# Transformer layers with feed-forward, stick-breaking, forgetting and memory attention

A Trainium2 kernel in Tile, and a series of changes to it. Each change is traced through the code, then its result is given.

Each layer of the kernel runs a feed-forward block, a mixing block with stick-breaking, forgetting and memory attention, and a second feed-forward block over 512 tokens of width 1024. Weights arrive by DMA into "raw" tiles and are split into a rounded and a remainder part, so that the PE forms a product from several F32R matmuls. A `Queue` of generator jobs emits the matmul work, and `weave` interleaves it in the code with the norm and attention chains up to a job limit. Norm sums lie in `acc` tiles that `rstd` overwrites with reciprocal roots, half of the tokens at a time. Tagged pools with few slots hold all tiles, and the framework derives the semaphores from the code order of reads and writes.

## The inputs

The reference program's inputs, by name, type and shape:

~~~text
x: float32 [1, 512, 1024]
mem: float32 [1, 256, 1024]
ffn1_pre_g: float32 [2, 1024]
ffn1_post_g: float32 [2, 1024]
ffn1_w_gate: float32 [2, 1024, 2816]
ffn1_w_up: float32 [2, 1024, 2816]
ffn1_w_down: float32 [2, 2816, 1024]
mix_pre_g: float32 [2, 1024]
mix_post_g: float32 [2, 1024]
w_in: float32 [2, 1024, 3592]
b_forget: float32 [2, 8]
mem_norm_g: float32 [1024]
w_mem_kv: float32 [2, 1024, 1024]
w_gate: float32 [2, 1024, 3072]
b_gate: float32 [2, 3072]
w_br_sb: float32 [2, 512, 1024]
w_br_fox: float32 [2, 512, 1024]
w_br_mem: float32 [2, 512, 1024]
w_out: float32 [2, 1024, 1024]
ffn2_pre_g: float32 [2, 1024]
ffn2_post_g: float32 [2, 1024]
ffn2_w_gate: float32 [2, 1024, 2816]
ffn2_w_up: float32 [2, 1024, 2816]
ffn2_w_down: float32 [2, 2816, 1024]
~~~

## The kernel

This version passes the check below. Parts that the changes do not touch are left out, as marked.

~~~python
import math
from contextlib import ExitStack
import concourse.bass as bass
import concourse.tile as tile
from concourse import mybir
from concourse.masks import make_identity
from concourse._compat import with_exitstack
F32 = mybir.dt.float32
F32R = mybir.dt.float32r
BF16 = mybir.dt.bfloat16
AF = mybir.ActivationFunctionType
ALU = mybir.AluOpType
AX = mybir.AxisListType
PSUM = bass.MemoryType.PSUM
P = 128
EPS = 1e-6
@with_exitstack
def kernel_body(
    ctx: ExitStack,
    tc: tile.TileContext,
    x: bass.AP,
    mem: bass.AP,
# ... lines 23 to 45 left out
):
    nc = tc.nc
    _, S, D = x.shape
    M = mem.shape[1]
    L = w_in.shape[0]
    NT = S // P
    ND = D // P
    MT = M // P
    HD = 64
    NP = 4
    NH = 8
    HEAD_ROWS = ((slice(0, HD), slice(HD, P), 0), (slice(HD, P), slice(0, HD), 1))
    NMH = 4
    FF_CHUNKS = (6, 8, 8)
    TRI = (0, 512, 896, 1152)
    TRIW = 1408
    QLO = (0, 128, 256, 256)
    cst = ctx.enter_context(tc.tile_pool(name="cst", bufs=1))
    sb = ctx.enter_context(tc.tile_pool(name="sb", bufs=1))
    ps = ctx.enter_context(tc.tile_pool(name="ps", bufs=1, space=PSUM))
    nc.scalar.preload_act_table_set("natural_log_exp_and_others")
    ident = cst.tile([P, P], F32, name="ident")
    make_identity(nc, ident)
    ident16 = cst.tile([P, P], BF16, name="ident16")
    mean_w = cst.tile([P, P], F32, name="mean_w")
    nc.vector.memset(mean_w[:], 1.0 / D)
    eps_t = cst.tile([P, 1], F32, name="eps_t")
    nc.vector.memset(eps_t[:], EPS)
    one_t = cst.tile([P, 1], F32, name="one_t")
    nc.vector.memset(one_t[:], 1.0)
    negones = cst.tile([P, P], F32R, name="negones")
    negtri = cst.tile([P, P], F32R, name="negtri")
    causal16 = cst.tile([P, P], BF16, name="causal16")
    strict16 = cst.tile([P, P], BF16, name="strict16")
    sel = cst.tile([104, NH], F32, name="sel")
    def tmp(name):
        return sb.tile([P, S], F32, tag="f32t", bufs=5, name=name)
    BUFS = {"u": 4, "v": 6, "q": 2, "k": 2, "o": 8, "tri": 2, "raw": 2, "rs": 1, "wh": 4, "wl": 4, "f": 4}
    def stile(shape, tag, name, dt=F32R):
        return sb.tile(shape, dt, tag=tag, bufs=BUFS[tag], name=name)
    def blk(tag, name):
        return stile([P, 2, S], tag, name)
    def pbank(tag, name):
        return ps.tile([P, S], F32, tag=tag, bufs=4, name=name)
    gain_srcs = (ffn1_pre_g, ffn1_post_g, mix_pre_g, mix_post_g, ffn2_pre_g, ffn2_post_g)
    LD = L * ND
    gains = cst.tile([P, 6, L, ND], F32, name="gains")
    memg = cst.tile([P, ND], F32, name="memg")
    nbgate = cst.tile([P, L, 3 * ND], F32, name="nbgate")
    bfor = cst.tile([104, L], F32, name="bfor")
    vec0 = cst.tile([LD, P], F32, name="vec0")
    nc.sync.dma_start(vec0[:], gain_srcs[0].rearrange("l (d p) -> (l d) p", p=P))
    def first_gain():
        pt = pbank("z", "vec0_t")
        nc.tensor.transpose(pt[:, 0:LD], vec0[:], ident[0:LD, 0:LD])
        nc.scalar.copy(gains[:, 0].rearrange("p l d -> p (l d)"), pt[:, 0:LD])
    def vectors():
        vecs, n = tmp("vecs"), 5 * LD + ND
        for i in range(1, 6):
            nc.gpsimd.dma_start(vecs[(i - 1) * LD:i * LD, 0:P], gain_srcs[i].rearrange("l (d p) -> (l d) p", p=P))
        nc.gpsimd.dma_start(vecs[5 * LD:n, 0:P], mem_norm_g.rearrange("(d p) -> d p", p=P))
        nc.gpsimd.dma_start(vecs[0:3 * LD, P:2 * P], b_gate.rearrange("l (d p) -> (l d) p", p=P))
        yield 0.0
        pt = pbank("z", "vecs_t")
        nc.tensor.transpose(pt[:, 0:n], vecs[0:n, 0:P], ident[0:n, 0:n])
        nc.tensor.transpose(pt[:, P:P + 3 * LD], vecs[0:3 * LD, P:2 * P], ident[0:3 * LD, 0:3 * LD])
        for i in range(1, 6):
            nc.scalar.mul(gains[:, i].rearrange("p l d -> p (l d)"), pt[:, (i - 1) * LD:i * LD],
                          0.5 if i in (1, 5) else 1.0)
        nc.scalar.copy(memg[:], pt[:, 5 * LD:n])
        nc.scalar.mul(nbgate[:].rearrange("p l d -> p (l d)"), pt[:, P:P + 3 * LD], -1.0)
        yield 0.2
    def more_constants():
        nc.vector.tensor_copy(ident16[:], ident[:])
        t0 = tmp("c0")
        nc.vector.memset(t0[:, :P], -1.0)
        nc.vector.tensor_copy(negones[:], t0[:, :P])
        nc.gpsimd.affine_select(out=t0[:, P:2 * P], in_=t0[:, :P], pattern=[[-1, P]], compare_op=ALU.is_ge,
                                fill=0.0, base=0, channel_multiplier=1)
        nc.vector.tensor_copy(negtri[:], t0[:, P:2 * P])
        nc.vector.memset(t0[:, 2 * P:3 * P], 0.0)
        nc.gpsimd.affine_select(out=t0[:, 3 * P:], in_=t0[:, 2 * P:3 * P], pattern=[[-1, P]], compare_op=ALU.is_ge,
                                fill=-1e30, base=0, channel_multiplier=1)
        nc.vector.tensor_copy(causal16[:], t0[:, 3 * P:])
        nc.gpsimd.affine_select(out=t0[:, 3 * P:], in_=t0[:, 2 * P:3 * P], pattern=[[1, P]], compare_op=ALU.is_gt,
                                fill=-1e30, base=0, channel_multiplier=-1)
        nc.vector.tensor_copy(strict16[:], t0[:, 3 * P:])
        t1 = tmp("c1")
        nc.vector.memset(t1[:104, :8], 0.0)
        for c in (0, 32, 64, 96):
            nc.vector.tensor_scalar(t1[c:c + 8, :8], ident[c:c + 8, c:c + 8], -1.0, None, ALU.mult)
        nc.vector.tensor_copy(sel[:], t1[:104, :8])
        nc.vector.memset(bfor[:], 0.0)
        with nc.allow_non_contiguous_dma(reason="small vectors"):
            for c in (0, 32, 64, 96):
                nc.gpsimd.dma_start(bfor[c:c + 8, :], b_forget.rearrange("l h -> h l"))
    HALVES = (slice(0, S // 2), slice(S // 2, S))
    FULL = slice(0, S)
    def halves_of(c):
        return [h for h in HALVES if c.start <= h.start < c.stop]
    def split(h_ap, l_ap, src, scale=None):
        if scale is None:
            nc.scalar.copy(h_ap, src)
            nc.vector.tensor_tensor(l_ap, src, h_ap.bitcast(F32), ALU.subtract)
        else:
            nc.scalar.activation(h_ap, src, AF.Copy, scale=scale)
            nc.vector.scalar_tensor_tensor(l_ap, src, scale, h_ap.bitcast(F32), ALU.mult, ALU.subtract)
# ... lines 153 to 156 left out
    def sigmoid_neg(t, z, bias):
        log1p_exp(t, z, bias=bias)
        nc.vector.scalar_tensor_tensor(t, z, bias, t, ALU.add, ALU.max)
        nc.scalar.activation(t, t, AF.Exp, scale=-1.0)
    def mm3(pt, lh, ll, rh, rl, start, stop, free=False):
        nc.tensor.matmul(pt, lh, rh, start=start, stop=False, skip_group_check=free)
        nc.tensor.matmul(pt, lh, rl, start=False, stop=False, skip_group_check=free)
        nc.tensor.matmul(pt, ll, rh, start=False, stop=stop, skip_group_check=free)
# ... lines 165 to 175 left out
    def pair_act(ts):
        return lambda k, c=FULL: (ts[k // 2][:, k % 2, 0, c], ts[k // 2][:, k % 2, 1, c])
    def list_act(ts):
        return lambda k, c=FULL: (ts[k][:, 0, c], ts[k][:, 1, c])
    PE_US = 1 / 2370.0
    class Unit:
        def __init__(self, src, k0, nk, c0, ncol, name, scale=None):
            self.tags = ("wh", "wl")
            self.src, self.k0, self.nk, self.c0, self.ncol, self.name, self.scale = src, k0, nk, c0, ncol, name, scale
            self.h = None
        def load(self):
            if self.h is not None:
                return
            shape = [P, self.nk, self.ncol]
            raw = stile(shape, "raw", "raw_" + self.name, F32)
            nc.sync.dma_start(raw[:], self.src[self.k0 * P:(self.k0 + self.nk) * P, self.c0:self.c0 + self.ncol]
                              .rearrange("(k p) c -> p k c", p=P))
            if isinstance(self.tags, str):
                both = stile([P, 2] + shape[1:], self.tags, "w_" + self.name)
                self.h, self.l = both[:, 0], both[:, 1]
            else:
                self.h = stile(shape, self.tags[0], "wh_" + self.name)[:]
                self.l = stile(shape, self.tags[1], "wl_" + self.name)[:]
            split(self.h, self.l, raw[:], scale=self.scale)
    def wpair(src, ktiles, c0, name, scale=None):
        return [Unit(src, k, min(4, ktiles - k), c0, 256, f"{name}_{k}", scale) for k in range(0, ktiles, 4)]
    class Queue:
        AHEAD = 4
        def __init__(self):
            self.jobs, self.at, self.gen, self.hold = [], 0, None, False
        def add(self, units, run):
            self.jobs.append((units, run))
            return len(self.jobs)
        def step(self, limit):
            while True:
                if self.gen is None:
# ... lines 212 to 222 left out
        def load_ahead(self, n=AHEAD):
            ahead, i = 0, self.at + 1
            while i < len(self.jobs) and ahead < n:
                for un in self.jobs[i][0]:
                    un.load()
                    ahead += 1
                i += 1
            self.hold = False
        def until(self, n):
            while self.step(n) is not None:
                pass
        def weave(self, chain, limit, later=None):
            t = 0.0
            for kind, us_ in chain:
                if kind == "pe":
                    t += us_
                    continue
                if kind == "open":
                    limit = later
                    continue
                if kind == "load":
                    self.load_ahead(us_)
                    continue
                ready = t + us_
                while t < ready:
                    dt = self.step(limit)
                    t = ready if dt is None else t + dt
    Q = Queue()
    def newton_rstd(r, nt, ms):
        nc.scalar.activation(r, ms, AF.Ln, bias=eps_t[:])
        nc.scalar.activation(r, r, AF.Exp, scale=-0.5)
        nc.vector.scalar_tensor_tensor(nt, ms, EPS, r, ALU.add, ALU.mult)
        nc.vector.scalar_tensor_tensor(nt, nt, -0.5, r, ALU.mult, ALU.mult)
        nc.vector.scalar_tensor_tensor(r, nt, 1.5, r, ALU.add, ALU.mult)
    class Norm:
        def __init__(self, name, tag=None):
            self.name, self.last = name, {}
            self.acc = stile([P, S], tag, "acc_" + name, F32) if tag else tmp("acc_" + name)
        def square(self, d, src, c):
            if d == 0:
                nc.scalar.square(self.acc[:, c], src)
                return
            sq = tmp(f"sq_{self.name}_{d}_{c.start}")
            nc.scalar.square(sq[:, c], src)
            self.accumulate(d, sq[:, c], c)
        def square2(self, i, src, c):
            n = c.stop - c.start
            sq = tmp(f"sq_{self.name}_{i}_{c.start}")
            s2 = sq[:, :2 * n].rearrange("p (e q) -> p e q", e=2)
            nc.scalar.square(s2, src)
            if i == 0:
                nc.gpsimd.tensor_tensor(self.acc[:, c], s2[:, 0], s2[:, 1], ALU.add)
            else:
                for e in range(2):
                    self.accumulate(2 * i + e, s2[:, e], c)
        def accumulate(self, d, sq, c):
            if d == ND - 1:
                self.last[c.start] = sq
            else:
                nc.gpsimd.tensor_tensor(self.acc[:, c], self.acc[:, c], sq, ALU.add)
        def rstd(self, c):
            pt = pbank("z", f"ms_{self.name}_{c.start}")
            nc.tensor.matmul(pt[:, c], mean_w[:], self.acc[:, c], start=True, stop=False)
            nc.tensor.matmul(pt[:, c], mean_w[:], self.last[c.start], start=False, stop=True)
            r = self.acc[:, c]
            newton_rstd(r, tmp(f"nt_{self.name}_{c.start}")[:, c], pt[:, c])
            return r.unsqueeze(1).broadcast_to([P, 2, c.stop - c.start])
    hT = []
    hsave = nc.dram_tensor("hsave", (ND // 2, P, 2, S), F32, kind="Internal").ap()
    def new_h(name):
        hT[:] = [stile([P, 2, S], "o", f"h{name}_{i}", F32) for i in range(ND // 2)]
    def new_f(name):
        return [stile([P, 2, S], "f", f"{name}_{i}", F32) for i in range(ND // 2)]
    class Sub:
        def __init__(self, name, g_post, g_pre, deferred=False):
            self.name, self.g_post, self.g_pre, self.deferred = name, g_post, g_pre, deferred
            self.us, self.turned = [], {}
        def begin(self):
            self.fs, self.nrm = new_f("f" + self.name), Norm("f" + self.name)
        def gained(self, d, c):
            f = self.fs[d // 2][:, d % 2]
            for h in halves_of(c):
                self.nrm.square(d, f[:, h], h)
            nc.scalar.activation(f[:, c], f[:, c], AF.Copy, scale=self.g_post[:, d:d + 1])
        def alloc(self):
            if not self.us:
                self.nxt = Norm("h" + self.name, "rs" if self.deferred else None)
                self.us = [stile([P, 2, 2, S], "u", f"us_{self.name}_{i}") for i in range(ND // 2)]
        def pre_h(self, i, c):
            for e in range(2):
                nc.scalar.activation(self.us[i][:, e, 0, c], hT[i][:, e, c], AF.Copy,
                                     scale=self.g_pre[:, 2 * i + e:2 * i + e + 1])
        def pre_l(self, i, c):
            for e in range(2):
                nc.vector.scalar_tensor_tensor(self.us[i][:, e, 1, c], hT[i][:, e, c],
                                               self.g_pre[:, 2 * i + e:2 * i + e + 1],
                                               self.us[i][:, e, 0, c].bitcast(F32), ALU.mult, ALU.subtract)
        def residual(self, c):
            r = self.nrm.rstd(c)
            yield ("pe", 0.9)
            yield ("wait", W_R0)
            if not self.deferred and c == HALVES[1]:
                self.nxt.rstd(HALVES[0])
                yield ("pe", 0.9)
            for i in range(ND // 2):
                f, h = self.fs[i][:, :, c], hT[i][:, :, c]
                nc.vector.tensor_tensor(f, f, r, ALU.mult)
                nc.vector.tensor_tensor(h, h, f, ALU.add)
                if self.deferred:
                    self.pre_h(i, c)
                    if i > 0:
                        self.pre_l(i - 1, c)
                        self.nxt.square2(i - 1, hT[i - 1][:, :, c], c)
                else:
                    self.nxt.square2(i, h, c)
                    for e in range(2):
                        nc.scalar.activation(f[:, e], h[:, e], AF.Copy, scale=self.g_pre[:, 2 * i + e:2 * i + e + 1])
                yield ("wait", W_PAIR)
            if self.deferred:
                i = ND // 2 - 1
                self.pre_l(i, c)
                self.nxt.square2(i, hT[i][:, :, c], c)
        def normed(self, c):
            r = self.nxt.acc[:, c].unsqueeze(1).broadcast_to([P, 2, c.stop - c.start])
            for i in range(ND // 2):
                f = self.fs[i][:, :, c]
                nc.vector.tensor_tensor(f, f, r, ALU.mult)
                split(self.us[i][:, :, 0, c], self.us[i][:, :, 1, c], f)
                yield ("wait", W_NPAIR)
        def token_h(self):
            self.hs = [stile([P, D], "v", f"hs{t}", F32) for t in range(NT)]
            for t in range(NT):
                for hf in range(2):
                    self.turn(hT, t, hf)
                    (nc.scalar.copy if hf else nc.vector.tensor_copy)(self.hs[t][:, hf * S:(hf + 1) * S], self.turned.pop((t, hf))[:])
                    yield 0.45
        def turn(self, src, t, hf):
            pt = self.turned[t, hf] = pbank("z", f"tt{t}_{hf}")
            for e in range(4):
                nc.tensor.transpose(pt[:, e * P:(e + 1) * P], src[2 * hf + e // 2][:, e % 2, t * P:(t + 1) * P], ident[:])
        def finish(self, c):
            tiles = range(c.start // P, c.stop // P)
            yield ("wait", W_RSTD)
            if c == HALVES[0]:
                for t in tiles:
                    self.turn(self.fs, t, 0)
            n = len(tiles)
            pt = pbank("z", f"ms_out{c.start}")
            for i, t in enumerate(tiles):
                for k, sq in enumerate((self.nrm.acc[:, c], self.nrm.last[c.start])):
                    nc.tensor.matmul(pt[:, i:i + 1], sq[:, i * P:(i + 1) * P], mean_w[:, 0:1],
                                     start=(i == 0 and k == 0), stop=(i == n - 1 and k == 1))
            st = sb.tile([P, 2 * n], F32, tag="st4", bufs=4, name=f"rst{c.start}")
            r, nt = st[:, :n], st[:, n:]
            newton_rstd(r, nt, pt[:, :n])
            for hf in range(2):
                for t in tiles:
                    if (t, hf) not in self.turned:
                        self.turn(self.fs, t, hf)
            yield ("pe", 1.5)
            for hf in range(2):
                for i, t in enumerate(tiles):
                    o = self.hs[t][:, hf * S:(hf + 1) * S]
                    nc.vector.scalar_tensor_tensor(o, self.turned.pop((t, hf))[:], r[:, i:i + 1], o, ALU.mult, ALU.add)
                    nc.sync.dma_start(out[0, t * P:(t + 1) * P, hf * S:(hf + 1) * S], o)
            if c == HALVES[0]:
                yield ("wait", 5.0)
                for t in range(c.stop // P, NT):
                    self.turn(self.fs, t, 0)
                yield ("pe", 0.9)
        def factors(self):
            yield ("wait", W_DF0)
            self.nxt.rstd(HALVES[0])
            yield ("pe", 0.9)
            yield ("wait", W_DF1)
            self.nxt.rstd(HALVES[1])
            yield ("pe", 0.9)
        def chain(self, c):
            self.alloc()
            Q.hold = True
            yield ("wait", W_RSTD)
            yield from self.residual(c)
            if c == HALVES[0]:
                yield ("load", 4)
            elif self.deferred:
                yield ("open", 0)
                yield from self.factors()
                yield ("load", 2)
            else:
                yield from self.normed(HALVES[0])
                yield ("load", 4)
                yield ("wait", W_RES)
                self.nxt.rstd(HALVES[1])
                yield ("pe", 0.9)
                yield ("wait", W_N0)
                yield from self.normed(HALVES[1])
    W_DF0, W_DF1 = 0.0, 4.0
    W_R0, W_PAIR, W_N0, W_NPAIR = 4.0, 1.6, 1.5, 1.3
    W_RSTD, W_RES = 2.0, 2.0
    def ffn(l, src, wg, wu, wd, dst, name, spare, aside=None):
        hid, st = {}, {}
        tags = ["q"] * 2 + ["k"] * 2 + ["o"] * 4 + ["v"] * 2
        act = lambda k, c=FULL: pair_act(src.us)(k, c)
        def hidden(f, pg, pu):
            s, r = tmp(f"s{name}_{f}"), src.nxt.acc
            nc.vector.tensor_tensor(s[:], pg[:], r[:], ALU.mult)
            nc.scalar.activation(s[:], s[:], AF.Silu)
            nc.vector.tensor_tensor(s[:], pu[:], s[:], ALU.mult)
            nc.gpsimd.tensor_tensor(s[:], s[:], r[:], ALU.mult)
            hid[f] = blk(tags[f % len(tags)], f"hid{name}_{f}")
            split(hid[f][:, 0], hid[f][:, 1], s[:])
            if f == sum(FF_CHUNKS) - 1:
                tc.keep_in_program_order(nc.scalar.preload_act_table_set("natural_log_exp_and_others"))
        def halved(f, ug, uu, half):
            if half == 0:
                st["p"] = [pbank("mm", f"p{x}{name}_{f + m}") for x in "gu" for m in range(2)]
            c = HALVES[half]
            for i, pt in enumerate(st["p"]):
                yield from gemm(pt[:, c], (ug, uu)[i // 2], i % 2, lambda k: act(k, c))
            if half == 1:
                for m in range(2):
                    hidden(f + m, st["p"][m], st["p"][2 + m])
        def gates(f, ug):
            st[f] = [pbank("mm", f"pg{name}_{f + m}") for m in range(2)]
            for m in range(2):
                yield from gemm(st[f][m][:], ug, m, act)
        def ups(f, uu):
            for m in range(2):
                pu = pbank("mm", f"pu{name}_{f + m}")
# ... lines 452 to 464 left out
        for ci, nch in enumerate(FF_CHUNKS):
            for f in range(f0, f0 + nch, 2):
                ug = wpair(wg[l], ND, f * P, f"g{name}_{f}")
                uu = wpair(wu[l], ND, f * P, f"u{name}_{f}")
                if f == 0:
                    marks["early"] = ug + uu
                    for un, place in zip(ug + uu, ("tri", "tri", (spare, spare), (spare, spare))):
                        un.tags = place
                    marks["first_a"] = Q.add(ug + uu, lambda ug=ug, uu=uu: halved(0, ug, uu, 0))
                    marks["first_b"] = Q.add([], lambda ug=ug, uu=uu: halved(0, ug, uu, 1))
                else:
                    Q.add(ug, lambda f=f, ug=ug: gates(f, ug))
                    Q.add(uu, lambda f=f, uu=uu: ups(f, uu))
            if ci == 0 and name == "a0":
                Q.add([], vectors)
            if aside is not None and ci == len(FF_CHUNKS) - 1:
                Q.add([], aside)
            hact = lambda k, c=FULL, f0=f0: (hid[f0 + k][:, 0, c], hid[f0 + k][:, 1, c])
            down(wd[l, f0 * P:(f0 + nch) * P], nch, hact, lambda d, pt, c, ci=ci: down_out(ci, d, pt, c),
                 f"d{name}_{ci}", marks if ci == len(FF_CHUNKS) - 1 else None)
            f0 += nch
        return marks
    def down(w, ktiles, act, emit, name, marks=None, slow_k=None):
        st = {}
        def group(dp, un):
            for m in range(2):
# ... lines 491 to 493 left out
                emit(d, pt, FULL)
        def late(uns, half):
            if half == 0:
                st["p"] = [pbank("mm", f"p{name}_{ND // 2 + i}") for i in range(4)]
# ... lines 498 to 516 left out
    mem_rstd = cst.tile([P, MT, 2], F32, name="mem_rstd")
# ... lines 518 to 550 left out
    def mem_kv(l, mn, ks, vs):
        mact = lambda k: (mn[0][:, k], mn[1][:, k])
        def keys(c, un):
            kt = stile([P, 2, 2, M], "v", f"mk{l}_{c}")
            for m in range(2):
                pt = pbank("mm", f"pmk{l}_{c}_{m}")
                yield from gemm(pt[:, :M], un, m, mact)
                split(kt[:, 0, m], kt[:, 1, m], pt[:, :M])
            ks.append(kt)
        def values(c, un):
            vt = stile([P, 2, MT, 256], "v", f"mv{l}_{c}")
            pt = yield from vproj(un, mact, range(MT), f"pmv{l}_{c}")
            split(vt[:, 0].rearrange("p t c -> p (t c)"), vt[:, 1].rearrange("p t c -> p (t c)"), pt[:])
            vs.append(vt)
        for c in range(2):
            un = wpair(w_mem_kv[l], ND, c * 256, f"mk{l}_{c}")
            Q.add(un, lambda c=c, un=un: keys(c, un))
        for c in range(2):
            un = wpair(w_mem_kv[l], ND, 512 + c * 256, f"mv{l}_{c}")
            last = Q.add(un, lambda c=c, un=un: values(c, un))
        return last
# ... lines 572 to 585 left out
    def tri_tile(name):
        t = stile([P, 2, TRIW], "tri", name)
        nc.gpsimd.memset(t[:, :, TRI[3]:TRI[3] + P].bitcast(F32), 0.0)
        return t
    def attend(pv, j, vts, pj, tri, ot, name):
        r, rl, _ = HEAD_ROWS[j]
        for kt in range(NT):
            lo = QLO[kt]
            v = vts[kt // 2][:, 2 * (kt % 2) + pj, 2 * j:2 * j + 2, :].rearrange("p e c -> p (e c)")
            for part in range(2):
                nc.tensor.matmul(pv[:, lo:], v, tri[:, part, TRI[kt]:TRI[kt] + S - lo], start=(kt == 0 and part == 0),
                                 stop=(kt == NT - 1 and part == 1), skip_group_check=True)
        s = tmp("s" + name)
        nc.scalar.copy(s[r], pv[rl])
        nc.vector.tensor_tensor(s[r], pv[r], s[r], ALU.add)
        split(ot[r, 0], ot[r, 1], s[r])
    def stick_head(q, k, vts, pj, j, ot, name):
        r = HEAD_ROWS[j][0]
        sp = tri_tile("sp" + name)
        rs = stile([P, 2, 640], "rs", "rs" + name)
        rest = (slice(0, 384), slice(384, 640))
        pzs, ts, order = {}, {}, (3, 2, 1, 0)
        for kt in order:
            lo, w = QLO[kt], S - kt * P
            pz = pzs[kt] = pbank("z", f"z{name}_{kt}")
            ks = slice(kt * P, (kt + 1) * P)
            nc.tensor.matmul(pz[:, lo:], k[:, j, ks], q[:, j, lo:], start=True, stop=False, skip_group_check=True)
            nc.tensor.matmul(pz[:, lo:], k[r, 2, ks], q[r, j, lo:], start=False, stop=False, skip_group_check=True)
            nc.tensor.matmul(pz[:, ks], ident16[:], strict16[:], start=False, stop=True, skip_group_check=True)
            zr = pz[:, kt * P:]
            t = tmp(f"t{name}_{kt}")
            log1p_exp(t[:, :w], zr)
            nc.vector.tensor_tensor(t[:, :w], zr, t[:, :w], ALU.max)
            a = TRI[kt] + kt * P - lo
            split(sp[:, 0, a:a + w], sp[:, 1, a:a + w], t[:, :w])
            if 0 < kt < NT - 1:
                nc.vector.tensor_tensor(t[:, P:w], t[:, P:w], ts[kt + 1][:, :w - P], ALU.add)
                c = rest[kt - 1]
                split(rs[:, 0, c], rs[:, 1, c], t[:, :w])
            ts[kt] = t
        yield ("pe", 1.5)
        yield ("wait", W_SB0)
        wt = tri_tile("w" + name)
        for kt in order:
            lo, w = QLO[kt], S - kt * P
            pz = pzs[kt]
            for part in range(2):
                if kt < 2:
                    nc.tensor.matmul(pz[:, (kt + 1) * P:], negones[:], rs[:, part, rest[kt]],
                                     start=False, stop=False, skip_group_check=True)
                elif kt == 2:
                    nc.tensor.matmul(pz[:, 2 * P:], negones[:], sp[:, part, TRI[3]:],
                                     start=False, stop=False, skip_group_check=True)
            for part in range(2):
                nc.tensor.matmul(pz[:, lo:], negtri[:], sp[:, part, TRI[kt]:TRI[kt] + S - lo],
                                 start=False, stop=(part == 1), skip_group_check=True)
            t = tmp(f"w{name}_{kt}")
            nc.scalar.activation(t[:, :w], pz[:, kt * P:], AF.Exp)
            a = TRI[kt] + kt * P - lo
            split(wt[:, 0, a:a + w], wt[:, 1, a:a + w], t[:, :w])
        yield ("pe", 2.0)
        yield ("wait", W_SB1)
        attend(pbank("mm", "pv" + name), j, vts, pj, wt, ot, name)
        yield ("pe", 1.2)
    def fox_pre(q, k, j, hd, cs, name):
        r, ro, _ = HEAD_ROWS[j]
        rs_ = slice(ro.start, min(ro.stop, 104))
        qk = stile([P, 2, 640], "rs", "qk" + name)
        nc.gpsimd.tensor_copy(qk[r, 0, :S], q[r, j])
        nc.gpsimd.tensor_copy(qk[r, 1, :S], k[r, 2])
        nc.gpsimd.memset(qk[ro, 0, :S].bitcast(F32), 1.0)
        nc.vector.tensor_scalar(qk[rs_, 1, :S], cs[rs_].bitcast(F32), sel[rs_, hd:hd + 1], None, ALU.mult)
        return qk
    def fox_head(q, k, vts, pj, j, qk, ot, name, ahead):
        rc = slice(0, 104 if j == 0 else P)
        ptile = []
        for i in range(NT):
            w = (i + 1) * P
            wp = max(w, 256)
            pz = pbank("z", f"z{name}_{i}")
            qs = slice(i * P, (i + 1) * P)
            nc.tensor.matmul(pz[:, :wp], q[:, j, qs], k[:, j, :wp], start=True, stop=False)
            nc.tensor.matmul(pz[:, :wp], qk[rc, 0, qs], qk[rc, 1, :wp], start=False, stop=False)
            nc.tensor.matmul(pz[:, qs], ident16[:], causal16[:], start=False, stop=True)
            st = sb.tile([P, 2], F32, tag="st", bufs=8, name=f"st{name}_{i}")
            nc.vector.tensor_reduce(st[:, 0:1], pz[:, :w], AX.X, ALU.max, negate=True)
            p = tmp(f"p{name}_{i}")
            nc.scalar.activation(p[:, :w], pz[:, :w], AF.Exp, bias=st[:, 0:1], accum_out=st[:, 1:2])
            nc.vector.reciprocal(st[:, 1:2], st[:, 1:2])
            nc.vector.tensor_scalar(p[:, :w], p[:, :w], st[:, 1:2], None, ALU.mult)
            ptile.append(p)
        yield ("pe", 1.5)
        yield ("wait", W_FX0)
        tri = tri_tile("pt" + name)
        for kt in range(NT):
            pt = pbank("z", f"pt{name}_{kt}")
            for i in range(kt, NT):
                nc.tensor.transpose(pt[:, i * P:(i + 1) * P], ptile[i][:, kt * P:(kt + 1) * P], ident[:])
            a = TRI[kt] + kt * P - QLO[kt]
            w = S - kt * P
            split(tri[:, 0, a:a + w], tri[:, 1, a:a + w], pt[:, kt * P:])
        yield ("pe", 1.1)
        yield ("wait", W_FX1)
        ahead()
        attend(pbank("mm", "pv" + name), j, vts, pj, tri, ot, name)
        yield ("pe", 1.2)
    def mem_head(q, ks, vs, hd, ot, name):
        scale = P ** -0.5
        pts = []
        for i2 in range(NT // 2):
            pz = pbank("z", f"z{name}_{i2}")
            for e in range(2):
                i = 2 * i2 + e
                qs = slice(i * P, (i + 1) * P)
                kk = ks[hd // 2]
                mm3(pz[:, e * M:(e + 1) * M], q[:, 0, qs], q[:, 1, qs],
                    kk[:, 0, hd % 2], kk[:, 1, hd % 2], e == 0, e == 1)
            st = sb.tile([P, 4], F32, tag="st4", bufs=4, name=f"st{name}_{i2}")
            p = tmp(f"p{name}_{i2}")
            nc.vector.tensor_reduce(st[:, 0:2], pz[:].rearrange("p (e m) -> p e m", e=2), AX.X, ALU.max, negate=True)
            nc.vector.tensor_scalar(st[:, 0:2], st[:, 0:2], scale, None, ALU.mult)
            for e in range(2):
                c = slice(e * M, (e + 1) * M)
                nc.scalar.activation(p[:, c], pz[:, c], AF.Exp, bias=st[:, e:e + 1], scale=scale,
                                     accum_out=st[:, 2 + e:3 + e])
            nc.vector.reciprocal(st[:, 2:4], st[:, 2:4])
            for e in range(2):
                c = slice(e * M, (e + 1) * M)
                nc.vector.tensor_scalar(p[:, c], p[:, c], st[:, 2 + e:3 + e], None, ALU.mult)
            pts.append(p)
        yield ("pe", 1.3)
        yield ("wait", W_MM0)
        tri = stile([P, 2, TRIW], "tri", "pt" + name)
        for kt in range(MT):
            pt = pbank("z", f"pt{name}_{kt}")
            for i in range(NT):
                a = (i % 2) * M + kt * P
                nc.tensor.transpose(pt[:, i * P:(i + 1) * P], pts[i // 2][:, a:a + P], ident[:])
            c = slice(kt * S, (kt + 1) * S)
            split(tri[:, 0, c], tri[:, 1, c], pt[:])
        yield ("pe", 0.9)
        yield ("wait", W_MM1)
        pv = pbank("mm", "pv" + name)
        for kt in range(MT):
            c = slice(kt * S, (kt + 1) * S)
            vc = slice((hd % 2) * P, (hd % 2 + 1) * P)
            v = vs[hd // 2]
            mm3(pv[:], v[:, 0, kt, vc], v[:, 1, kt, vc], tri[:, 0, c], tri[:, 1, c], kt == 0, kt == MT - 1)
        split(ot[:, 0], ot[:, 1], pv[:])
        yield ("pe", 1.3)
    W_SB0, W_SB1 = 7.0, 7.0
    W_FX0, W_FX1 = 6.0, 5.0
    W_MM0, W_MM1 = 4.0, 3.5
    def forget_cumsum(l, act, holder):
        raw = sb.tile([P, ND, NH], F32, tag="wfr", bufs=1, name=f"wfr{l}")
        with nc.allow_non_contiguous_dma(reason="eight columns"):
            nc.sync.dma_start(raw[:], w_in[l, :, 3072:3080].rearrange("(k p) c -> p k c", p=P))
        wf = [stile([P, ND, 104], "v", f"wf{l}_{i}") for i in range(2)]
        for i in range(2):
            nc.gpsimd.memset(wf[i][:].bitcast(F32), 0.0)
        for c in (0, 32, 64, 96):
            split(wf[0][:, :, c:c + 8], wf[1][:, :, c:c + 8], raw[:])
        pt = pbank("mm", f"pfl{l}")
        for k in range(ND):
            mm3(pt[:104], wf[0][:, k], wf[1][:, k], *act(k), k == 0, k == ND - 1)
            yield 3 * S * PE_US
        a, b = tmp(f"fa{l}"), tmp(f"fb{l}")
        nc.vector.tensor_scalar(b[:104], pt[:104], bfor[:, l:l + 1], -1.0, ALU.add, ALU.mult)
        log1p_exp(a[:104], b[:104])
        nc.vector.tensor_tensor(a[:104], b[:104], a[:104], ALU.max)
        nc.vector.tensor_tensor_scan(b[:104], one_t[:104].broadcast_to([104, S]), a[:104], 0.0, ALU.mult, ALU.subtract)
        cs = sb.tile([104, S], F32R, tag="cs", bufs=1, name=f"cs{l}")
        nc.vector.tensor_copy(cs[:], b[:104])
        for c in (32, 96):
            nc.vector.tensor_tensor(cs[c:c + 8], b[c:c + 8], cs[c:c + 8].bitcast(F32), ALU.subtract)
        holder["cs"] = cs
    def mixing(l, src, ks, vs, dst):
        act = lambda k, c=FULL: pair_act(src.us)(k, c)
        st, marks = {}, {}
        def q_mem(uns, half):
            if half == 0:
                st["p"] = [pbank("mm", f"pqm{l}_{i}") for i in range(NMH)]
# ... lines 768 to 849 left out
        def run():
# ... lines 851 to 854 left out
            def mems():
                gens = [mem_head(st["qm"][i], ks, vs, i, st["o", 2][i], f"m{l}_{i}") for i in range(NMH)]
                def part(g):
                    for kind, us_ in g:
                        yield (kind, us_)
                        if kind == "wait":
                            return
                yield from part(gens[0])
                for i in range(NMH):
                    if i + 1 < NMH:
                        yield from ((k_, u_) for k_, u_ in part(gens[i + 1]) if k_ == "pe")
                    yield from gens[i]
            Q.weave(mems(), marks[0, 0])
            fx = {}
            for br in range(2):
                st["o", br] = [blk("o", f"o{l}_{br}_{p}") for p in range(NP)]
                for p in range(NP):
                    Q.until(marks[br, p])
                    q, k = st["q", br, p], st["k", br, p]
                    vt = st["v", br, p // 2]
                    for j in range(2):
                        nm = f"{'sf'[br]}{l}_{p}_{j}"
                        ot = st["o", br][p]
                        if br == 0:
                            head = stick_head(q, k, vt, p % 2, j, ot, nm)
                        else:
                            def pre(p, j):
                                if j == 2:
                                    p, j = p + 1, 0
                                if p < NP and (p, j) not in fx and ("k", br, p) in st:
                                    fx[p, j] = fox_pre(st["q", br, p], st["k", br, p], j, 2 * p + j, st["cs"], f"{l}_{p}_{j}")
                            pre(p, j)
                            head = fox_head(q, k, vt, p % 2, j, fx[p, j], ot, nm, lambda p=p, j=j: pre(p, j + 1))
                        Q.weave(head, marks["m", br, p])
                Q.until(marks["m", br, NP - 1])
        marks["run"] = run
        return marks
    LAYERS = range(L)
    kvs = [([], []) for _ in LAYERS]
    subs = [Sub("x", None, gains[:, 0, 0], True)]
    for l in LAYERS:
        subs.append(Sub(f"a{l}", gains[:, 1, l], gains[:, 2, l]))
        subs.append(Sub(f"b{l}", gains[:, 3, l], gains[:, 4, l], True))
        subs.append(Sub(f"c{l}", gains[:, 5, l], gains[:, 0, l + 1] if l < L - 1 else None, l < L - 1))
    def start(sub, half):
        c = HALVES[half]
        for t in range(2 * half, 2 * half + 2):
            ts_ = slice(t * P, (t + 1) * P)
            for hf in range(2):
                pt = pbank("z", f"xt{t}_{hf}")
                for e in range(4):
                    d = 4 * hf + e
                    nc.tensor.transpose(pt[:, e * P:(e + 1) * P], xraw[t][:, d * P:(d + 1) * P], ident[:])
                for i in range(2):
                    nc.vector.tensor_copy(hT[2 * hf + i][:, :, ts_],
                                          pt[:, i * 256:(i + 1) * 256].rearrange("p (e q) -> p e q", e=2))
            yield ("pe", 0.9)
        if half == 0:
            first_gain()
        for i in range(ND // 2):
            sub.pre_h(i, c)
            sub.pre_l(i, c)
        for i in range(ND // 2):
            sub.nxt.square2(i, hT[i][:, :, c], c)
        if half == 1:
            yield ("open", 0)
            yield from sub.factors()
    def boundary(sub, before, after, later=None, early=()):
        Q.until(before["late_a"] - 1)
        for un in early:
            un.load()
        Q.until(before["late_a"])
        Q.weave(sub.chain(HALVES[0]), before["late_b"])
        Q.until(before["late_b"])
        Q.weave(sub.chain(HALVES[1]), after, later)
    new_h("x")
    subs[0].alloc()
    xraw = [stile([P, D], "v", f"xraw{t}", F32) for t in range(NT)]
    mc = None
    for l in LAYERS:
        i, mn = 3 * l, []
        ma = ffn(l, subs[i], ffn1_w_gate, ffn1_w_up, ffn1_w_down, subs[i + 1], f"a{l}", "v",
                 lambda l=l, mn=mn: mem_norm(l, mn))
        kv_end = mem_kv(l, mn, *kvs[l])
        mb = mixing(l, subs[i + 1], *kvs[l], subs[i + 2])
        if l == 0:
            for half, limit in enumerate((0, ma["first_a"])):
                for t in range(2 * half, 2 * half + 2):
                    nc.sync.dma_start(xraw[t][:], x[0, t * P:(t + 1) * P, :])
                for un in Q.jobs[0][0][2 * half:2 * half + 2]:
                    un.load()
                Q.weave(start(subs[0], half), limit, ma["first_b"])
            more_constants()
        else:
            boundary(subs[i], mc, ma["first_a"], ma["first_b"], ma["early"])
        boundary(subs[i + 1], ma, kv_end)
        mb["run"]()
        mc = ffn(l, subs[i + 2], ffn2_w_gate, ffn2_w_up, ffn2_w_down, subs[i + 3], f"c{l}", "o",
                 subs[i + 3].token_h if l == L - 1 else None)
        boundary(subs[i + 2], mb, mc["first_a"], mc["first_b"], mc["early"])
    Q.until(mc["late_a"])
    Q.weave(subs[-1].finish(HALVES[0]), mc["late_b"])
    Q.until(mc["late_b"])
    for step in subs[-1].finish(HALVES[1]):
        pass
_INS = ['x', 'mem', 'ffn1_pre_g', 'ffn1_post_g', 'ffn1_w_gate', 'ffn1_w_up', 'ffn1_w_down',
# ... lines 961 to 963 left out
def kernel(**inputs):
# ... lines 965 to 969 left out
    for name in _INS:
        a = _np.ascontiguousarray(inputs[name])
        arrays[f"in_{name}_dram"] = a
        args.append(nc.dram_tensor(f"in_{name}_dram", a.shape, mybir.dt.from_np(a.dtype), kind="ExternalInput").ap())
    args.append(nc.dram_tensor("out_0_dram", (1, 512, 1024), F32, kind="ExternalOutput").ap())
# ... lines 975 to 979 left out
~~~

## The check

Each version is built for the chip and then run in the instruction-level simulator with its race detector on. The run must end, and the outputs must be finite and agree with the reference within bounds. A version can fail by a data race (a PSUM bank conflict among them), a semaphore race, a deadlock, NaN or inf, wrong values, a read of memory that it has not written, or a refusal by the build. The simulator fills memory that was never written with NaN and refuses most reads of bytes that still belong to an earlier tile. Tile gives a tile its slot at its first write; tiles of one tag take their slots in the order in which the code first writes them, while other ready work may be reordered; a deadlock over slots is found when the kernel is built.

## Change 1, to the kernel above

~~~diff
--- before.py
+++ after.py
@@ -77,7 +77,7 @@
     negtri = cst.tile([P, P], F32R, name="negtri")
     causal16 = cst.tile([P, P], BF16, name="causal16")
     strict16 = cst.tile([P, P], BF16, name="strict16")
-    sel = cst.tile([104, NH], F32, name="sel")
+    sel = cst.tile([104, NH], F32R, name="sel")
     def tmp(name):
         return sb.tile([P, S], F32, tag="f32t", bufs=5, name=name)
     BUFS = {"u": 4, "v": 6, "q": 2, "k": 2, "o": 8, "tri": 2, "raw": 2, "rs": 1, "wh": 4, "wl": 4, "f": 4}
@@ -236,9 +236,6 @@
             for kind, us_ in chain:
                 if kind == "pe":
                     t += us_
-                    continue
-                if kind == "open":
-                    limit = later
                     continue
                 if kind == "load":
                     self.load_ahead(us_)
@@ -405,7 +402,6 @@
             if c == HALVES[0]:
                 yield ("load", 4)
             elif self.deferred:
-                yield ("open", 0)
                 yield from self.factors()
                 yield ("load", 2)
             else:
@@ -647,17 +643,9 @@
         yield ("wait", W_SB1)
         attend(pbank("mm", "pv" + name), j, vts, pj, wt, ot, name)
         yield ("pe", 1.2)
-    def fox_pre(q, k, j, hd, cs, name):
-        r, ro, _ = HEAD_ROWS[j]
-        rs_ = slice(ro.start, min(ro.stop, 104))
-        qk = stile([P, 2, 640], "rs", "qk" + name)
-        nc.gpsimd.tensor_copy(qk[r, 0, :S], q[r, j])
-        nc.gpsimd.tensor_copy(qk[r, 1, :S], k[r, 2])
-        nc.gpsimd.memset(qk[ro, 0, :S].bitcast(F32), 1.0)
-        nc.vector.tensor_scalar(qk[rs_, 1, :S], cs[rs_].bitcast(F32), sel[rs_, hd:hd + 1], None, ALU.mult)
-        return qk
-    def fox_head(q, k, vts, pj, j, qk, ot, name, ahead):
-        rc = slice(0, 104 if j == 0 else P)
+    def fox_head(q, k, vts, pj, j, hd, cs, ot, name):
+        r = HEAD_ROWS[j][0]
+        rc = slice(j * HD, j * HD + 40)
         ptile = []
         for i in range(NT):
             w = (i + 1) * P
@@ -665,7 +653,8 @@
             pz = pbank("z", f"z{name}_{i}")
             qs = slice(i * P, (i + 1) * P)
             nc.tensor.matmul(pz[:, :wp], q[:, j, qs], k[:, j, :wp], start=True, stop=False)
-            nc.tensor.matmul(pz[:, :wp], qk[rc, 0, qs], qk[rc, 1, :wp], start=False, stop=False)
+            nc.tensor.matmul(pz[:, :wp], q[r, j, qs], k[r, 2, :wp], start=False, stop=False)
+            nc.tensor.matmul(pz[:, :wp], sel[rc, hd:hd + 1].broadcast_to([40, P]), cs[rc, :wp], start=False, stop=False)
             nc.tensor.matmul(pz[:, qs], ident16[:], causal16[:], start=False, stop=True)
             st = sb.tile([P, 2], F32, tag="st", bufs=8, name=f"st{name}_{i}")
             nc.vector.tensor_reduce(st[:, 0:1], pz[:, :w], AX.X, ALU.max, negate=True)
@@ -674,7 +663,7 @@
             nc.vector.reciprocal(st[:, 1:2], st[:, 1:2])
             nc.vector.tensor_scalar(p[:, :w], p[:, :w], st[:, 1:2], None, ALU.mult)
             ptile.append(p)
-        yield ("pe", 1.5)
+        yield ("pe", 2.6)
         yield ("wait", W_FX0)
         tri = tri_tile("pt" + name)
         for kt in range(NT):
@@ -686,7 +675,6 @@
             split(tri[:, 0, a:a + w], tri[:, 1, a:a + w], pt[:, kt * P:])
         yield ("pe", 1.1)
         yield ("wait", W_FX1)
-        ahead()
         attend(pbank("mm", "pv" + name), j, vts, pj, tri, ot, name)
         yield ("pe", 1.2)
     def mem_head(q, ks, vs, hd, ot, name):
@@ -865,12 +853,11 @@
                         yield from ((k_, u_) for k_, u_ in part(gens[i + 1]) if k_ == "pe")
                     yield from gens[i]
             Q.weave(mems(), marks[0, 0])
-            fx = {}
             for br in range(2):
                 st["o", br] = [blk("o", f"o{l}_{br}_{p}") for p in range(NP)]
                 for p in range(NP):
                     Q.until(marks[br, p])
-                    q, k = st["q", br, p], st["k", br, p]
+                    q, k = st.pop(("q", br, p)), st.pop(("k", br, p))
                     vt = st["v", br, p // 2]
                     for j in range(2):
                         nm = f"{'sf'[br]}{l}_{p}_{j}"
@@ -878,13 +865,7 @@
                         if br == 0:
                             head = stick_head(q, k, vt, p % 2, j, ot, nm)
                         else:
-                            def pre(p, j):
-                                if j == 2:
-                                    p, j = p + 1, 0
-                                if p < NP and (p, j) not in fx and ("k", br, p) in st:
-                                    fx[p, j] = fox_pre(st["q", br, p], st["k", br, p], j, 2 * p + j, st["cs"], f"{l}_{p}_{j}")
-                            pre(p, j)
-                            head = fox_head(q, k, vt, p % 2, j, fx[p, j], ot, nm, lambda p=p, j=j: pre(p, j + 1))
+                            head = fox_head(q, k, vt, p % 2, j, 2 * p + j, st["cs"], ot, nm)
                         Q.weave(head, marks["m", br, p])
                 Q.until(marks["m", br, NP - 1])
         marks["run"] = run
~~~

The change removes `fox_pre` and its `qk` tile, has `fox_head` multiply `q`, `k` and an F32R `sel` against `cs` directly, pops `q` and `k` from `st`, and drops the "open" branch of `weave`. Two things are to be checked: whether the 40 `sel` rows in `rc` select exactly the two `cs` parts of head `hd`, and whether the "open" still yielded by `start` is harmless in `weave`.

`more_constants` leaves in `sel` the value -1 at row `c + hd`, column `hd`, for `c` in 0, 32, 64, 96, and 0 elsewhere; F32R holds both exactly. `forget_cumsum` leaves the rounded sum of head `hd` in rows `hd` and `64 + hd` of `cs`, and the remainder in rows `32 + hd` and `96 + hd`. `rc` is rows 0 to 39 for `j` 0 and 64 to 103 for `j` 1, so column `hd` meets one rounded part and one remainder. The rows between hold finite sums, since `wf` and `bfor` are zero there, and `sel` multiplies them by 0. Every query row of `pz` receives minus the full sum.

`start` yields `("open", 0)` when `half == 1`. In `weave` the kind is neither "pe" nor "load", so `ready` equals `t` and `while t < ready` makes no trip. `limit` stays `ma["first_a"]`, and `halved` calls `hidden` only in `first_b`. Both `rstd` calls of `factors` are issued before `hidden` reads `nxt.acc`.

Verdict: it passes the check.

Result: the version passed the check.

## Change 2, on top of change 1

~~~diff
--- before.py
+++ after.py
@@ -318,9 +318,6 @@
             r = self.nrm.rstd(c)
             yield ("pe", 0.9)
             yield ("wait", W_R0)
-            if not self.deferred and c == HALVES[1]:
-                self.nxt.rstd(HALVES[0])
-                yield ("pe", 0.9)
             for i in range(ND // 2):
                 f, h = self.fs[i][:, :, c], hT[i][:, :, c]
                 nc.vector.tensor_tensor(f, f, r, ALU.mult)
@@ -402,6 +399,7 @@
             if c == HALVES[0]:
                 yield ("load", 4)
             elif self.deferred:
+                yield ("open", 0)
                 yield from self.factors()
                 yield ("load", 2)
             else:
~~~

The change deletes the call `self.nxt.rstd(HALVES[0])` from `residual` and yields "open" again in the deferred branch of `chain`. Two things are to be checked: whether `self.nxt.acc` holds the reciprocal root for the first half when `normed(HALVES[0])` reads it, and whether `weave` treats the "open" entry without disturbing the order of queue jobs and `factors`.

For sub `a0`, `square2` sums the squares of `d` 0 to 6 into `acc`, and `accumulate` keeps `d` 7 in `last`. Only `rstd` turns this into a reciprocal root, written over `self.acc[:, c]`. In `chain(HALVES[1])` the one remaining `rstd` call on `nxt` is `self.nxt.rstd(HALVES[1])`, issued after `yield from self.normed(HALVES[0])`. So `normed` multiplies tokens 0 to 255 by a seven-term sum of squares: near 7 for features of mean square 1, where the factor should be 1.

`us` feeds both `q` and `k`, so a logit between two such tokens grows some 49 times. `stick_head` takes `kt` in the order 3, 2, 1, 0. Keys 256 to 511 and their queries are normalized; `kt` 1 brings the first keys of the wrong half. `log1p_exp(t[:, :w], zr)` exponentiates `pz[:, 128:]` there, and fp32 overflows above 88.7, which a true logit of 2 already passes.

The "open" entry finds no branch in `weave`; `ready` equals `t`, so it steps no job and disturbs no order.

Verdict: it produces NaN or inf.

Result: the version produced NaN or inf.

~~~text
NonfiniteError: dt.float32@zs0_0_0_1_4007_set+128:[[512, 128], [1, 384]]_acted has 2528 nonfinite elements, 5.143229166666666%
~~~

## Change 3, on top of change 1

~~~diff
--- before.py
+++ after.py
@@ -237,6 +237,9 @@
                 if kind == "pe":
                     t += us_
                     continue
+                if kind == "open":
+                    limit = later
+                    continue
                 if kind == "load":
                     self.load_ahead(us_)
                     continue
@@ -318,9 +321,6 @@
             r = self.nrm.rstd(c)
             yield ("pe", 0.9)
             yield ("wait", W_R0)
-            if not self.deferred and c == HALVES[1]:
-                self.nxt.rstd(HALVES[0])
-                yield ("pe", 0.9)
             for i in range(ND // 2):
                 f, h = self.fs[i][:, :, c], hT[i][:, :, c]
                 nc.vector.tensor_tensor(f, f, r, ALU.mult)
@@ -340,7 +340,9 @@
                 self.pre_l(i, c)
                 self.nxt.square2(i, hT[i][:, :, c], c)
         def normed(self, c):
-            r = self.nxt.acc[:, c].unsqueeze(1).broadcast_to([P, 2, c.stop - c.start])
+            r = self.nxt.rstd(c)
+            yield ("pe", 0.9)
+            yield ("wait", W_N0)
             for i in range(ND // 2):
                 f = self.fs[i][:, :, c]
                 nc.vector.tensor_tensor(f, f, r, ALU.mult)
@@ -399,21 +401,18 @@
             Q.hold = True
             yield ("wait", W_RSTD)
             yield from self.residual(c)
-            if c == HALVES[0]:
-                yield ("load", 4)
-            elif self.deferred:
-                yield from self.factors()
-                yield ("load", 2)
-            else:
-                yield from self.normed(HALVES[0])
-                yield ("load", 4)
-                yield ("wait", W_RES)
-                self.nxt.rstd(HALVES[1])
-                yield ("pe", 0.9)
-                yield ("wait", W_N0)
-                yield from self.normed(HALVES[1])
-    W_DF0, W_DF1 = 0.0, 4.0
-    W_R0, W_PAIR, W_N0, W_NPAIR = 4.0, 1.6, 1.5, 1.3
+            if self.deferred:
+                if c == HALVES[0]:
+                    yield ("wait", W_DF)
+                else:
+                    yield from self.factors()
+                    yield ("load", 2)
+                return
+            yield ("load", 4)
+            yield ("wait", W_RES)
+            yield from self.normed(c)
+    W_DF, W_DF0, W_DF1 = 0.0, 0.0, 4.0
+    W_R0, W_PAIR, W_N0, W_NPAIR = 1.5, 2.2, 1.5, 1.3
     W_RSTD, W_RES = 2.0, 2.0
     def ffn(l, src, wg, wu, wd, dst, name, spare, aside=None):
         hid, st = {}, {}
@@ -464,8 +463,8 @@
                 uu = wpair(wu[l], ND, f * P, f"u{name}_{f}")
                 if f == 0:
                     marks["early"] = ug + uu
-                    for un, place in zip(ug + uu, ("tri", "tri", (spare, spare), (spare, spare))):
-                        un.tags = place
+                    for un, tags in zip(ug + uu, ("tri", "tri", (spare, spare), (spare, spare))):
+                        un.tags = tags
                     marks["first_a"] = Q.add(ug + uu, lambda ug=ug, uu=uu: halved(0, ug, uu, 0))
                     marks["first_b"] = Q.add([], lambda ug=ug, uu=uu: halved(0, ug, uu, 1))
                 else:
@@ -730,7 +729,7 @@
             nc.sync.dma_start(raw[:], w_in[l, :, 3072:3080].rearrange("(k p) c -> p k c", p=P))
         wf = [stile([P, ND, 104], "v", f"wf{l}_{i}") for i in range(2)]
         for i in range(2):
-            nc.gpsimd.memset(wf[i][:].bitcast(F32), 0.0)
+            nc.vector.memset(wf[i][:].bitcast(F32), 0.0)
         for c in (0, 32, 64, 96):
             split(wf[0][:, :, c:c + 8], wf[1][:, :, c:c + 8], raw[:])
         pt = pbank("mm", f"pfl{l}")
@@ -898,16 +897,15 @@
         for i in range(ND // 2):
             sub.nxt.square2(i, hT[i][:, :, c], c)
         if half == 1:
-            yield ("open", 0)
             yield from sub.factors()
-    def boundary(sub, before, after, later=None, early=()):
+    def boundary(sub, before, now, after, early=()):
         Q.until(before["late_a"] - 1)
         for un in early:
             un.load()
         Q.until(before["late_a"])
-        Q.weave(sub.chain(HALVES[0]), before["late_b"])
+        Q.weave(sub.chain(HALVES[0]), now)
         Q.until(before["late_b"])
-        Q.weave(sub.chain(HALVES[1]), after, later)
+        Q.weave(sub.chain(HALVES[1]), after)
     new_h("x")
     subs[0].alloc()
     xraw = [stile([P, D], "v", f"xraw{t}", F32) for t in range(NT)]
@@ -919,20 +917,20 @@
         kv_end = mem_kv(l, mn, *kvs[l])
         mb = mixing(l, subs[i + 1], *kvs[l], subs[i + 2])
         if l == 0:
-            for half, limit in enumerate((0, ma["first_a"])):
+            for half in range(2):
                 for t in range(2 * half, 2 * half + 2):
                     nc.sync.dma_start(xraw[t][:], x[0, t * P:(t + 1) * P, :])
                 for un in Q.jobs[0][0][2 * half:2 * half + 2]:
                     un.load()
-                Q.weave(start(subs[0], half), limit, ma["first_b"])
+                Q.weave(start(subs[0], half), ma["first_b"])
             more_constants()
         else:
-            boundary(subs[i], mc, ma["first_a"], ma["first_b"], ma["early"])
-        boundary(subs[i + 1], ma, kv_end)
+            boundary(subs[i], mc, mc["late_b"], ma["first_b"], ma["early"])
+        boundary(subs[i + 1], ma, kv_end, mb["first_a"])
         mb["run"]()
         mc = ffn(l, subs[i + 2], ffn2_w_gate, ffn2_w_up, ffn2_w_down, subs[i + 3], f"c{l}", "o",
                  subs[i + 3].token_h if l == L - 1 else None)
-        boundary(subs[i + 2], mb, mc["first_a"], mc["first_b"], mc["early"])
+        boundary(subs[i + 2], mb, mb["late_b"], mc["first_b"], mc["early"])
     Q.until(mc["late_a"])
     Q.weave(subs[-1].finish(HALVES[0]), mc["late_b"])
     Q.until(mc["late_b"])
~~~

The change moves `rstd` into `normed`, normalizes each half in its own `chain`, resets waits and `weave` limits, and moves the `wf` memset to the vector engine. Two things are to be checked: whether jobs up to `mb["first_a"]` read only parts of `us` that `normed` has written, and whether `first_b` reads second-half `us` only after `pre_h` and `pre_l` write it.

`chain(HALVES[0])` ends in `yield from self.normed(c)`, whose `split` writes the first half of `us` before the weave up to `mb["first_a"]` begins. In `start`, `pre_h` and `pre_l` precede the waits of `factors`. In a deferred `chain(HALVES[1])`, however, `first_b` is the limit throughout `residual`, so no printed line keeps that job behind the last `self.pre_l(i, c)`. This second fault needs a running program; the build stops earlier.

The loop `for un, tags in zip(` rebinds the `tags` of `ffn`, which `hidden` reads later. For `a0` it ends as `("v", "v")`, so every `hid` tile takes tag "v", with 6 slots. Chunk 0 has 6 tiles. Chunk 1 has 8: tiles 6 to 11 fill the slots and tile 12 waits. Tile 6 is released only after the `down` matmuls of all eight `d`. Each output sums `k` 0 to 7, tiles 12 and 13 included, so `d` 0 to 3 hold the four "mm" banks unfinished and `d` 4 gets none. Tile 12 waits for tile 6, and tile 6 for tile 12.

Verdict: it deadlocks.

Result: the version deadlocked.

~~~text
DeadlockException: Deadlock detected!
Tile wfr1_14028 (needed by I-14029, InstDMACopy from kernel.py::729) is waiting for a slot of tag 'wfr' of pool 'sb' (bufs=1); all of that tag's slots are held by wfr0_3545.
Tile hida0_12_1563 (needed by I-1564, InstTensorCopy from kernel.py::148) is waiting for a slot of tag 'v' of pool 'sb' (bufs=6); all of that tag's slots are held by hida0_10_1423, hida0_11_1456, hida0_6_1143, hida0_7_1176, hida0_8_1283, hida0_9_1316.
Tile wh_da0_1_3_0_1665 (needed by I-1667, InstTensorCopy from kernel.py::148) is waiting for a slot of tag 'wh' of pool 'sb' (bufs=4); all of that tag's slots are held by wh_da0_1_0_4_1467, wh_da0_1_1_4_1529, wh_da0_1_2_0_1601, wh_da0_1_2_4_1607.
[cut]
~~~

## Change 4, to the kernel above

~~~diff
--- before.py
+++ after.py
@@ -69,6 +69,8 @@
     ident16 = cst.tile([P, P], BF16, name="ident16")
     mean_w = cst.tile([P, P], F32, name="mean_w")
     nc.vector.memset(mean_w[:], 1.0 / D)
+    mean_r = cst.tile([P, P], F32R, name="mean_r")
+    nc.vector.tensor_copy(mean_r[:], mean_w[:])
     eps_t = cst.tile([P, 1], F32, name="eps_t")
     nc.vector.memset(eps_t[:], EPS)
     one_t = cst.tile([P, 1], F32, name="one_t")
@@ -80,7 +82,7 @@
     sel = cst.tile([104, NH], F32, name="sel")
     def tmp(name):
         return sb.tile([P, S], F32, tag="f32t", bufs=5, name=name)
-    BUFS = {"u": 4, "v": 6, "q": 2, "k": 2, "o": 8, "tri": 2, "raw": 2, "rs": 1, "wh": 4, "wl": 4, "f": 4}
+    BUFS = {"u": 4, "v": 6, "q": 2, "k": 2, "o": 8, "tri": 2, "raw": 2, "rs": 1, "cs": 1, "wh": 4, "wl": 4, "f": 4}
     def stile(shape, tag, name, dt=F32R):
         return sb.tile(shape, dt, tag=tag, bufs=BUFS[tag], name=name)
     def blk(tag, name):
@@ -93,11 +95,11 @@
     memg = cst.tile([P, ND], F32, name="memg")
     nbgate = cst.tile([P, L, 3 * ND], F32, name="nbgate")
     bfor = cst.tile([104, L], F32, name="bfor")
-    vec0 = cst.tile([LD, P], F32, name="vec0")
-    nc.sync.dma_start(vec0[:], gain_srcs[0].rearrange("l (d p) -> (l d) p", p=P))
+    vec0 = tmp("vec0")[:LD, :P]
+    nc.sync.dma_start(vec0, gain_srcs[0].rearrange("l (d p) -> (l d) p", p=P))
     def first_gain():
         pt = pbank("z", "vec0_t")
-        nc.tensor.transpose(pt[:, 0:LD], vec0[:], ident[0:LD, 0:LD])
+        nc.tensor.transpose(pt[:, 0:LD], vec0, ident[0:LD, 0:LD])
         nc.scalar.copy(gains[:, 0].rearrange("p l d -> p (l d)"), pt[:, 0:LD])
     def vectors():
         vecs, n = tmp("vecs"), 5 * LD + ND
@@ -255,9 +257,12 @@
         nc.vector.scalar_tensor_tensor(nt, nt, -0.5, r, ALU.mult, ALU.mult)
         nc.vector.scalar_tensor_tensor(r, nt, 1.5, r, ALU.add, ALU.mult)
     class Norm:
-        def __init__(self, name, tag=None):
-            self.name, self.last = name, {}
-            self.acc = stile([P, S], tag, "acc_" + name, F32) if tag else tmp("acc_" + name)
+        def __init__(self, name, urgent=True):
+            self.name, self.urgent, self.last = name, urgent, {}
+            if urgent:
+                self.acc = tmp("acc_" + name)[:]
+            else:
+                self.acc = stile([P, S], "rs", "acc_" + name, F32)[:]
         def square(self, d, src, c):
             if d == 0:
                 nc.scalar.square(self.acc[:, c], src)
@@ -276,14 +281,20 @@
                 for e in range(2):
                     self.accumulate(2 * i + e, s2[:, e], c)
         def accumulate(self, d, sq, c):
-            if d == ND - 1:
+            if self.urgent and d == ND - 1:
                 self.last[c.start] = sq
             else:
                 nc.gpsimd.tensor_tensor(self.acc[:, c], self.acc[:, c], sq, ALU.add)
         def rstd(self, c):
             pt = pbank("z", f"ms_{self.name}_{c.start}")
-            nc.tensor.matmul(pt[:, c], mean_w[:], self.acc[:, c], start=True, stop=False)
-            nc.tensor.matmul(pt[:, c], mean_w[:], self.last[c.start], start=False, stop=True)
+            if self.urgent:
+                nc.tensor.matmul(pt[:, c], mean_w[:], self.acc[:, c], start=True, stop=False)
+                nc.tensor.matmul(pt[:, c], mean_w[:], self.last[c.start], start=False, stop=True)
+            else:
+                p = stile([P, 2, S // 2], "cs", f"parts_{self.name}_{c.start}")
+                split(p[:, 0], p[:, 1], self.acc[:, c])
+                nc.tensor.matmul(pt[:, c], mean_r[:], p[:, 0], start=True, stop=False)
+                nc.tensor.matmul(pt[:, c], mean_r[:], p[:, 1], start=False, stop=True)
             r = self.acc[:, c]
             newton_rstd(r, tmp(f"nt_{self.name}_{c.start}")[:, c], pt[:, c])
             return r.unsqueeze(1).broadcast_to([P, 2, c.stop - c.start])
@@ -306,7 +317,7 @@
             nc.scalar.activation(f[:, c], f[:, c], AF.Copy, scale=self.g_post[:, d:d + 1])
         def alloc(self):
             if not self.us:
-                self.nxt = Norm("h" + self.name, "rs" if self.deferred else None)
+                self.nxt = Norm("h" + self.name, not self.deferred)
                 self.us = [stile([P, 2, 2, S], "u", f"us_{self.name}_{i}") for i in range(ND // 2)]
         def pre_h(self, i, c):
             for e in range(2):
@@ -390,8 +401,8 @@
                 for t in range(c.stop // P, NT):
                     self.turn(self.fs, t, 0)
                 yield ("pe", 0.9)
-        def factors(self):
-            yield ("wait", W_DF0)
+        def factors(self, first=0.0):
+            yield ("wait", W_DF0 + first)
             self.nxt.rstd(HALVES[0])
             yield ("pe", 0.9)
             yield ("wait", W_DF1)
@@ -416,7 +427,7 @@
                 yield ("pe", 0.9)
                 yield ("wait", W_N0)
                 yield from self.normed(HALVES[1])
-    W_DF0, W_DF1 = 0.0, 4.0
+    W_DF0, W_DF1 = 1.0, 5.0
     W_R0, W_PAIR, W_N0, W_NPAIR = 4.0, 1.6, 1.5, 1.3
     W_RSTD, W_RES = 2.0, 2.0
     def ffn(l, src, wg, wu, wd, dst, name, spare, aside=None):
@@ -425,10 +436,10 @@
         act = lambda k, c=FULL: pair_act(src.us)(k, c)
         def hidden(f, pg, pu):
             s, r = tmp(f"s{name}_{f}"), src.nxt.acc
-            nc.vector.tensor_tensor(s[:], pg[:], r[:], ALU.mult)
+            nc.vector.tensor_tensor(s[:], pg[:], r, ALU.mult)
             nc.scalar.activation(s[:], s[:], AF.Silu)
             nc.vector.tensor_tensor(s[:], pu[:], s[:], ALU.mult)
-            nc.gpsimd.tensor_tensor(s[:], s[:], r[:], ALU.mult)
+            nc.gpsimd.tensor_tensor(s[:], s[:], r, ALU.mult)
             hid[f] = blk(tags[f % len(tags)], f"hid{name}_{f}")
             split(hid[f][:, 0], hid[f][:, 1], s[:])
             if f == sum(FF_CHUNKS) - 1:
@@ -733,7 +744,7 @@
             mm3(pv[:], v[:, 0, kt, vc], v[:, 1, kt, vc], tri[:, 0, c], tri[:, 1, c], kt == 0, kt == MT - 1)
         split(ot[:, 0], ot[:, 1], pv[:])
         yield ("pe", 1.3)
-    W_SB0, W_SB1 = 7.0, 7.0
+    W_SB0, W_SB1 = 8.0, 6.0
     W_FX0, W_FX1 = 6.0, 5.0
     W_MM0, W_MM1 = 4.0, 3.5
     def forget_cumsum(l, act, holder):
@@ -896,6 +907,7 @@
         subs.append(Sub(f"a{l}", gains[:, 1, l], gains[:, 2, l]))
         subs.append(Sub(f"b{l}", gains[:, 3, l], gains[:, 4, l], True))
         subs.append(Sub(f"c{l}", gains[:, 5, l], gains[:, 0, l + 1] if l < L - 1 else None, l < L - 1))
+    W_ST = 10.0
     def start(sub, half):
         c = HALVES[half]
         for t in range(2 * half, 2 * half + 2):
@@ -918,7 +930,7 @@
             sub.nxt.square2(i, hT[i][:, :, c], c)
         if half == 1:
             yield ("open", 0)
-            yield from sub.factors()
+            yield from sub.factors(W_ST)
     def boundary(sub, before, after, later=None, early=()):
         Q.until(before["late_a"] - 1)
         for un in early:
~~~

The change sums deferred norms fully in `acc`, splits them into a `parts` tile of tag "cs" for F32R matmuls with `mean_r`, moves `vec0` to `tmp`, and retunes waits. Two things are to be checked: whether each `parts` tile and `cs` take the single "cs" slot only after its previous holder's last read, and whether `hidden` reads `src.nxt.acc` only after both `rstd` calls.

Tag "cs" has one slot, and both `parts` (2 x 256 values) and `cs` (512 values) take 2 KiB per partition. In `rstd`, `split` writes `parts` and two matmuls read it, all issued before the next `rstd`. `forget_cumsum` works on `us` of sub `a`, made after the preceding `factors`. `cs` is last read by `fox_pre` for head 7 inside `mb["run"]()`, and `boundary(subs[i + 2]` with its `factors` is issued after that. Every holder's last read precedes the next holder's first write and depends on nothing later, so the slot circulates. `accumulate` also adds `d` 7 into `acc`, so the matmuls see all eight squares.

`hidden` stands at the end of `first_b`, behind four groups of eight k-tiles. At three products of 256 columns, `PE_US` prices them at 10.4 µs, and `first_a` the same. After "open", `factors` waits 1.0 and 5.0 µs before the second `rstd`, less than 10.4. In `start` it waits 11.0 and 5.0 with `first_a` untouched, less than 20.7. `hidden` is issued after both.

Verdict: it passes the check.

Result: the version passed the check.

## Change 5, on top of change 4

~~~diff
--- before.py
+++ after.py
@@ -414,7 +414,8 @@
             yield ("wait", W_RSTD)
             yield from self.residual(c)
             if c == HALVES[0]:
-                yield ("load", 4)
+                if not self.deferred:
+                    yield ("load", 4)
             elif self.deferred:
                 yield ("open", 0)
                 yield from self.factors()
~~~

The change makes `chain` yield its first-half "load" only for subs that are not deferred, so a deferred sub loads ahead only after `factors`. Two things are to be checked: whether every job that `step` starts while `Q.hold` stays set has its units loaded before its matmuls read them, and whether the later `load` calls keep an order of "raw", "wh" and "wl" first writes that the slots can satisfy.

The removed entry stood behind `residual`, so in the version it starts from `Q.hold` was also set when the first wait of `chain(HALVES[0])` started `late_b`; `load_ahead` begins at `self.at + 1` and never serves the current job. `chain(HALVES[1])` sets `Q.hold = True` itself, and its limits admit only `first_a` and `first_b`. The four units of `first_a` are `early`, loaded by `un.load()` in `boundary`; `first_b` is added with `[]`. `gates` for `f` 2 lies behind the limit, and `("load", 2)` loads its two units inside the chain and clears `hold` for the jobs that follow.

`load_ahead` walks `self.jobs` upward and `load` returns at once when `h` is set, so each unit takes its slots once, and the units in "wh" and "wl" take them in queue order. The `early` units put their parts in "tri" and the spare tag. The 4 slots of "wh" and of "wl" therefore come free from matmuls of earlier jobs, and "raw" from the `split` in the same `load`. No first write in these tags waits for a matmul of a job behind its unit's own.

Verdict: it passes the check.

Result: the version passed the check.

## Change 6, on top of change 1

~~~diff
--- before.py
+++ after.py
@@ -237,6 +237,9 @@
                 if kind == "pe":
                     t += us_
                     continue
+                if kind == "open":
+                    limit = later
+                    continue
                 if kind == "load":
                     self.load_ahead(us_)
                     continue
@@ -402,6 +405,7 @@
             if c == HALVES[0]:
                 yield ("load", 4)
             elif self.deferred:
+                yield ("open", 0)
                 yield from self.factors()
                 yield ("load", 2)
             else:
@@ -413,7 +417,7 @@
                 yield ("wait", W_N0)
                 yield from self.normed(HALVES[1])
     W_DF0, W_DF1 = 0.0, 4.0
-    W_R0, W_PAIR, W_N0, W_NPAIR = 4.0, 1.6, 1.5, 1.3
+    W_R0, W_PAIR, W_N0, W_NPAIR = 1.5, 2.2, 1.5, 1.3
     W_RSTD, W_RES = 2.0, 2.0
     def ffn(l, src, wg, wu, wd, dst, name, spare, aside=None):
         hid, st = {}, {}
~~~

The change restores "open" in `weave` and in the deferred branch of `chain`, and sets `W_R0` to 1.5 and `W_PAIR` to 2.2. Two things are to be checked: whether `hidden` in the `first_b` job is issued only after both `rstd` calls of `factors` have written `nxt.acc`, and whether the five "f32t" slots suffice for the tiles held through `residual` under the new interleaving.

`halved` calls `hidden` only at `half == 1`, after four groups of eight k-tiles. At three products of 256 columns, `PE_US` makes that 10.4 µs, and `first_a` as much. Until "open" the limit is `first_a`, which contains no `hidden`. From "open" to the second `rstd`, `factors` yields waits of 0.0 and 4.0 µs. In `chain` that ends inside the 10.4 µs of `first_b`, in `start` inside `first_a`. `hidden` is issued after both halves of `nxt.acc` are written.

For sub `a`, four "f32t" tiles are held: `nrm.acc`, `nrm.last[256]` from `late_b`, `nxt.acc` and `nxt.last[0]`. The fifth slot serves passing tiles: each `sq` is read by the accumulation directly behind it, each `nt` inside `newton_rstd`. `residual(HALVES[1])` releases `nrm.last[256]` in its first `rstd` and `nxt.last[0]` in `self.nxt.rstd(HALVES[0])`, before its own `sq` tiles. A deferred sub keeps `nxt.acc` in "rs". Among the "f32t" writes, `W_R0` and `W_PAIR` only shift where the squares of `late_b` fall, so five slots suffice.

Verdict: it passes the check.

Result: the version passed the check.
